# A change to a kernel

A Trainium2 kernel in raw Bass. Each change is traced through the code before it is run; then its result is given, and at the end why.

## The inputs

From the reference program:

~~~python
D_MODEL = 1024
BATCH = 1
SEQ = 512
DEPTH = 1
HEAD_DIM = 64
MOBA_HEADS = 8
MOBA_BLOCK = 256
MOBA_TOPK = 3
SWA_Q_HEADS = 8
SWA_KV_HEADS = 2
SWA_WINDOW = 128
N_REL_BUCKETS = 32
REL_MAX_DISTANCE = 2048
D_FF = 4 * D_MODEL
Q_CHUNK = 128
NORM_EPS = 1e-6
MOBA_WIDTH = MOBA_HEADS * HEAD_DIM
SWA_Q_WIDTH = SWA_Q_HEADS * HEAD_DIM
SWA_KV_WIDTH = SWA_KV_HEADS * HEAD_DIM
N_ATTN_HEADS = MOBA_HEADS + SWA_Q_HEADS
IN_WIDTH = 3 * MOBA_WIDTH + SWA_Q_WIDTH + 2 * SWA_KV_WIDTH + 2 * D_MODEL
kernel_name = "hybrid_moba_swa_gated_block"
_drawn_inputs = setup_inputs
def setup_inputs(seed: int = 0) -> dict:
    key = jax.random.key(seed)
    ks = jax.random.split(key, 20)
    f32 = jnp.float32
    nrm = lambda k, shape, s: jax.random.normal(k, shape, f32) * s
    return {
        "x": nrm(ks[0], (BATCH, SEQ, D_MODEL), 1.0),
        "rel_bias": nrm(ks[1], (N_REL_BUCKETS, N_ATTN_HEADS), 0.5),
        "g_mix": 1.0 + nrm(ks[2], (DEPTH, D_MODEL), 0.02),
        "w_in": nrm(ks[3], (DEPTH, D_MODEL, IN_WIDTH), D_MODEL ** -0.5),
        "b_gate": nrm(ks[4], (DEPTH, 2 * D_MODEL), 0.02),
        "q_norm_a": 1.0 + nrm(ks[5], (DEPTH, HEAD_DIM), 0.02),
        "k_norm_a": 1.0 + nrm(ks[6], (DEPTH, HEAD_DIM), 0.02),
        "q_norm_b": 1.0 + nrm(ks[7], (DEPTH, HEAD_DIM), 0.02),
        "k_norm_b": 1.0 + nrm(ks[8], (DEPTH, HEAD_DIM), 0.02),
        "sinks": nrm(ks[9], (DEPTH, SWA_Q_HEADS), 0.5),
        "w_branch_a": nrm(ks[10], (DEPTH, MOBA_WIDTH, D_MODEL), MOBA_WIDTH ** -0.5),
        "w_branch_b": nrm(ks[11], (DEPTH, SWA_Q_WIDTH, D_MODEL), SWA_Q_WIDTH ** -0.5),
        "w_out": nrm(ks[12], (DEPTH, D_MODEL, D_MODEL), D_MODEL ** -0.5),
        "g_ffn": 1.0 + nrm(ks[13], (DEPTH, D_MODEL), 0.02),
        "w_ff1": nrm(ks[14], (DEPTH, D_MODEL, D_FF), D_MODEL ** -0.5),
        "w_ff2": nrm(ks[15], (DEPTH, D_FF, D_MODEL), D_FF ** -0.5),
    }
def setup_inputs(seed=0):
    import zlib
    import numpy as np
    out = dict(_drawn_inputs(seed))
    spreads = {}
    factors = {'g_mix': 8.0,
     'b_gate': 8.0,
     'q_norm_a': 8.0,
     'k_norm_a': 8.0,
     'q_norm_b': 8.0,
     'k_norm_b': 8.0,
     'sinks': 29.841,
     'g_ffn': 8.669}
    for name, (base, spread) in spreads.items():
        noise = np.random.default_rng([zlib.crc32(name.encode()), seed]).standard_normal(out[name].shape)
        drawn = base * np.exp(spread * noise) if base else spread * noise
        out[name] = __import__('jax').numpy.asarray(drawn.astype(out[name].dtype))
    for name, factor in factors.items():
        out[name] = (out[name] * factor).astype(out[name].dtype)
    return out
~~~

## The kernel

This version passes the check below. Parts that the changes do not touch are left out, as marked.

~~~python
import numpy as np
import concourse.bass as bass
from concourse import mybir
from contextlib import ExitStack
D, S, HD, DFF = 1024, 512, 64, 4096
P = 128
KT = D // P
QT = S // P
NBUCKET, MAXDIST, WINDOW = 32, 2048, 128
EPS = 1e-6
MASK = -1e30
NH = 16
KV_B, V_B = 0, 5
N_QKV, N_GATE, N_BRANCH, N_OUT = 18, 16, 8, 8
G_GATE = N_QKV
G_BRANCH = G_GATE + N_GATE
G_OUT = G_BRANCH + N_BRANCH
G_FF = G_OUT + N_OUT
CHUNKS = 4
PER_CHUNK = 16
N_SLABS = G_FF + CHUNKS * PER_CHUNK
LATE = G_BRANCH + 2
LOOP_FROM = LATE + 2
RAW, WS = 4, 2
FIRST = 2
N_REST = KT // FIRST - 1
WARM_UP = 10
QKV_KIND = ["k", "q", "q", "q", "q", "v"] + ["k", "q"] * 4 + ["v"] * 4
QKV_TILE = [0, 1, 2, 3, 4, 0] + [5, 9, 6, 10, 7, 11, 8, 12] + [1, 2, 3, 4]
K_SLAB = {t: g for g, t in enumerate(QKV_TILE) if QKV_KIND[g] == "k"}
Y_B, Y_A = 1, 9
C_MIX, C_FFN, C_BGATE, C_NORM, C_SINK, N_PAR = 0, 8, 16, 32, 36, 44
T_A, T_B, N_TAB = 0, 640, 1024
STEPS = 4 * NH // 2
def norm_column(slab):
    return C_NORM + (0 if slab < V_B else 2) + (QKV_KIND[slab] == "q")
def build(nc, x_t, slabs, params, table, onehot, tab_dram, out):
    F32, R = mybir.dt.float32, mybir.dt.float32r
    ALU, ACT = mybir.AluOpType, mybir.ActivationFunctionType
    ctx = ExitStack()
    with ctx:
        def sb(name, shape, dt):
            return ctx.enter_context(nc.sbuf_tensor(name, shape, dt))
        def sem(name):
            return ctx.enter_context(nc.semaphore(name))
        w_raw = sb("w_raw", [P, RAW, D], F32)
        w_hi, w_lo = sb("w_hi", [P, WS, D], R), sb("w_lo", [P, WS, D], R)
        x_hi, x_lo = sb("x_hi", [P, KT, S], R), sb("x_lo", [P, KT, S], R)
        qk_hi, qk_lo = sb("qk_hi", [P, 13, S], R), sb("qk_lo", [P, 13, S], R)
        v_parts = sb("v_parts", [P, 5, QT, 4, HD], R)
# ... lines 51 to 62 left out
        bank = [ctx.enter_context(nc.psum_tensor(f"bank{i}", [P, 512], F32)) for i in range(8)]
# ... lines 64 to 74 left out
        tmp_a, tmp_b = probs[:, 0, :], probs[:, 1, :]
        arrived = [sem(f"slab_arrived{i}") for i in range(RAW)]
        x_arrived = [sem(f"x_arrived{i}") for i in range(KT)]
        par_arrived = sem("par_arrived")
        tab_arrived = sem("tab_arrived")
# ... lines 80 to 84 left out
        w_hi_ready, w_lo_ready = sem("w_hi_ready"), sem("w_lo_ready")
        slab_done = sem("slab_done")
        acc_read = sem("acc_read")
        x_hi_ready, x_lo_ready = sem("x_hi_ready"), sem("x_lo_ready")
        xsq_ready, xsum_ready = sem("xsq_ready"), sem("xsum_ready")
        first_arrived = [sem("first_arrived0"), sem("first_arrived1")]
        first_ready = sem("first_ready")
        rest_ready = sem("rest_ready")
# ... lines 93 to 108 left out
        m_hi_ready, m_lo_ready = sem("m_hi_ready"), sem("m_lo_ready")
        x2_arrived = [sem(f"x2_arrived{i}") for i in range(KT)]
        x1_hi_ready, x1_lo_ready = sem("x1_hi_ready"), sem("x1_lo_ready")
        x1sq_ready, x1sum_ready = sem("x1sq_ready"), sem("x1sum_ready")
# ... lines 113 to 117 left out
        def qk_count(slab):
            return sum(kind != "v" for kind in QKV_KIND[:slab])
        def v_count(slab):
            return sum(kind == "v" for kind in QKV_KIND[:slab])
        def read(g):
            return g - N_QKV + 1
        def acc(g):
            return bank[{3: 5, 4: 6, 5: 7}.get(g, g % 3)]
        N_QK, N_V = qk_count(N_QKV), v_count(N_QKV)
        def key_tiles(i, qt):
            return QT - 1 - qt, min(2, qt + 1) if i < 8 else qt + 1
        HEADS = [slice(0, HD), slice(HD, P)]
        def units(step):
            p, qt = step // QT, QT - 1 - step % QT
            return [(2 * step + e, 2 * p + e, e, qt) for e in range(2)]
        def slot(u):
            return (u % 4) ^ 2
        def reversed_tiles(i, qt):
            k0, nk = key_tiles(i, qt)
            return slice(P * k0, P * (k0 + nk))
        def q_tile(i):
            return (1 + i // 2) if i < 8 else (Y_A + i // 2 - 4)
        def k_tile(i):
            return 0 if i < 8 else 5 + i // 2 - 4
        def y_tile(p):
            return (Y_B + p) if p < 4 else (Y_A + p - 4)
        def branch_banks(n):
            return (bank[3], bank[1]) if n % 2 else (bank[0], bank[4])
        def y_bank(e):
            return bank[2] if e else bank[7]
        def y_part(i):
            return store[0:HD, 14 + i % 2, :] if i < NH - 4 else bias_m[0:HD, i % 2, :]
        HALF_TOKENS = [slice(0, S // 2), slice(S // 2, S)]
        block = ctx.enter_context(nc.Block())
        @block.sync
        def _(sp):
            def load_slab(g):
                if g >= RAW:
                    if g < RAW + 2:
                        sp.wait_ge(first_ready, g - RAW + 1)
                    if g > RAW:
                        sp.wait_ge(w_lo_ready, g - RAW)
                    else:
                        sp.wait_ge(rest_ready, N_REST)
                sp.dma_start(w_raw[:, g % RAW, :], slabs[g]).then_inc(arrived[g % RAW], 16)
            def load_first(g):
                sp.dma_start(w_raw[:, g, 0:FIRST * P], slabs[g][:, 0:FIRST * P]).then_inc(first_arrived[g], 16)
            def load_rest(g):
                sp.dma_start(w_raw[:, g, FIRST * P:D], slabs[g][:, FIRST * P:D]).then_inc(arrived[g], 16)
            def load_bias(i):
                if i >= 4:
                    sp.wait_ge(max_ready, 8 * (i // 2 - 1))
                else:
                    sp.wait_ge(tab_stored, 16)
                at, n = (T_B, 2 * P) if i < 8 else (T_A, S)
                src = bass.AP(tensor=tab_dram.tensor, offset=i * N_TAB + at, ap=[[1, P], [1, n]])
                sp.dma_start(bias_m[:, i % 4, 0:n], src).then_inc(bias_arrived[i % 4], 16)
            sp.dma_start(par[:, :], params).then_inc(par_arrived, 16)
            for k in range(KT):
                sp.dma_start(store[:, k, :], x_t[k]).then_inc(x_arrived[k], 16)
                if k == 0:
                    load_first(0)
                if k == 1:
                    load_rest(0)
            load_first(1)
            load_rest(1)
            sp.dma_start(hot, onehot).then_inc(tab_arrived, 16)
            sp.dma_start(tabw[0:NBUCKET, :], table).then_inc(tab_arrived, 16)
            for g in range(2, G_FF):
                if g == 14:
                    sp.wait_ge(tab_copied, 2)
                    sp.dma_start(tab_dram, tab).then_inc(tab_stored, 16)
                if g == 16:
                    for i in range(4):
                        load_bias(i)
                if g >= G_GATE + 7 and (g - G_GATE - 3) % 2 == 0 and g - G_GATE - 3 < NH:
                    load_bias(g - G_GATE - 3)
                    load_bias(g - G_GATE - 2)
                if G_BRANCH + 6 <= g < G_OUT + 6:
                    n = g - G_BRANCH - 6
                    sp.wait_ge(acc_read, read(G_BRANCH + n))
                    sp.dma_start(store[:, n, :], x_t[n]).then_inc(x2_arrived[n], 16)
                load_slab(g)
            with sp.Fori(0, CHUNKS) as c:
                for k in range(PER_CHUNK):
                    g = sp.snap(c * PER_CHUNK + (G_FF + k))
                    sp.wait_ge(w_lo_ready, c * PER_CHUNK + (G_FF + k - RAW))
                    sp.dma_start(w_raw[:, (G_FF + k) % RAW, :],
                                 slabs[bass.ds(g, 1)].rearrange("a p n -> (a p) n")
                                 ).then_inc(arrived[(G_FF + k) % RAW], 16)
            for n in range(KT - 1):
                sp.wait_ge(out_ready, n + 1)
                sp.dma_start(out[n], store[:, 8 + n, :]).then_inc(out_stored, 16)
            for h, part in enumerate(HALF_TOKENS):
                sp.wait_ge(out_ready, KT + h)
                sp.dma_start(out[KT - 1][:, part], store[:, 8 + KT - 1, part]).then_inc(out_stored, 16)
            sp.wait_ge(out_stored, 16 * (KT + 1))
        @block.gpsimd
        def _(pool):
            pool.memset(ident[:, :], 0.0).then_inc(ident_ready, 1)
            pool.wait_ge(ident_ready, 1)
            pool.affine_select(out=ident[:, :], in_=ident[:, :], compare_op=ALU.not_equal, fill=1.0,
                               base=0, pattern=[[-1, P]], channel_multiplier=1).then_inc(ident_ready, 1)
            def split_lo(g, count):
                pool.wait_ge(w_hi_ready, count)
                pool.tensor_tensor(w_lo[:, g % WS, :], w_raw[:, g % RAW, :],
                                   w_hi[:, g % WS, :].bitcast(F32), ALU.subtract).then_inc(w_lo_ready, 1)
            for g in range(2):
                pool.wait_ge(w_hi_ready, 2 * g + 2)
                for k in range(FIRST, KT, FIRST):
                    part = slice(P * k, P * (k + FIRST))
                    pool.tensor_tensor(w_lo[:, g, part], w_raw[:, g, part], w_hi[:, g, part].bitcast(F32),
                                       ALU.subtract).then_inc(w_lo_ready if g and k + FIRST == KT else rest_ready, 1)
            def qk_split_lo(g):
                t, n = QKV_TILE[g], qk_count(g)
                pool.wait_ge(qk_hi_ready, n + 1)
                pool.tensor_tensor(qk_lo[:, t, :], pre[n % 2], qk_hi[:, t, :].bitcast(F32),
                                   ALU.subtract).then_inc(qk_lo_ready, 1)
            def normalise(step):
                for u, i, e, qt in units(step):
                    n = P * key_tiles(i, qt)[1]
                    pool.wait_ge(rec_ready, step + 1)
                    pool.tensor_scalar(probs[:, u % 4, 0:n], probs[:, u % 4, 0:n], rec[:, u % 8:u % 8 + 1], 1.0,
                                       ALU.mult, ALU.mult).then_inc(probs_ready, 1)
            def y_lo(p):
                pool.wait_ge(y_hi_ready, p + 1)
                pool.tensor_tensor(qk_lo[:, y_tile(p), :], y_both[:, :], qk_hi[:, y_tile(p), :].bitcast(F32),
                                   ALU.subtract).then_inc(y_lo_ready, 1)
            for s in range(2, G_GATE + 2):
                split_lo(s, s + 3)
                g = s - 4 if s <= V_B + 3 else s - 3
                if 0 <= g < N_QKV and QKV_KIND[g] != "v":
                    qk_split_lo(g)
            for step in range(STEPS + 1):
                if step >= 1:
                    normalise(step - 1)
                if step >= 3 and step % 2:
                    s = G_GATE + 2 + (step - 3) // 2
                    split_lo(s, s + 3)
                if step >= 8 and step % 4 == 0:
                    y_lo(step // 4 - 2)
            split_lo(G_BRANCH + 1, G_BRANCH + 4)
            split_lo(LATE + 1, LATE + 4)
            with pool.Fori(0, (N_SLABS - LOOP_FROM) // RAW) as c:
                for k in range(RAW):
                    split_lo(LOOP_FROM + k, c * RAW + (LOOP_FROM + k + 3))
        @block.scalar
        def _(act):
            def split_hi(g, c=None):
                at = 0 if c is None else c * PER_CHUNK
                act.wait_ge(arrived[g % RAW], 16 * (g // RAW + 1) + (0 if c is None else c * (16 * PER_CHUNK // RAW)))
                if g >= WS:
                    act.wait_ge(slab_done, at + (g - WS + 1))
                act.activation(w_hi[:, g % WS, :], w_raw[:, g % RAW, :], ACT.Copy).then_inc(w_hi_ready, 1)
            def hi_part(g, part, loaded):
                act.wait_ge(loaded, 16)
                act.activation(w_hi[:, g, part], w_raw[:, g, part], ACT.Copy).then_inc(w_hi_ready, 1)
            act.preload_act_table_set("natural_log_exp_and_others")
            act.wait_ge(par_arrived, 16)
            for k in range(KT):
                if k == 1:
                    hi_part(0, slice(0, FIRST * P), first_arrived[0])
                if k == 2:
                    hi_part(0, slice(FIRST * P, D), arrived[0])
                act.wait_ge(x_arrived[k], 16)
                act.activation(x_hi[:, k, :], store[:, k, :], ACT.Copy,
                               scale=par[:, C_MIX + k:C_MIX + k + 1]).then_inc(x_hi_ready, 1)
            hi_part(1, slice(0, FIRST * P), first_arrived[1])
            hi_part(1, slice(FIRST * P, D), arrived[1])
            for k in range(KT):
                if k == 3:
                    split_hi(2)
                if k > 4:
                    act.wait_ge(xsum_ready, k - 4)
                act.activation(xsq[k % 4] if k else x_sum, store[:, k, :], ACT.Square).then_inc(xsq_ready, 1)
            def qkv_square(g):
                if QKV_KIND[g] != "v":
                    n = qk_count(g)
                    act.wait_ge(slab_done, g + 1)
                    if n:
                        act.wait_ge(sq_lo_ready, n)
                        act.wait_ge(ss_done, n)
                    act.activation(sq_hi, acc(g)[:, :], ACT.Square).then_inc(sq_ready, 1)
                    act.activation(sq, acc(g)[:, :], ACT.Square).then_inc(sq_ready, 1)
            def power(out_, square, in_, ready, count):
                act.activation(out_, in_, ACT.Ln).then_inc(ready, 1)
                act.wait_ge(ready, count - 2)
                act.activation(out_, out_, ACT.Exp, scale=-0.5).then_inc(ready, 1)
                act.wait_ge(ready, count - 1)
                act.activation(square, out_, ACT.Square).then_inc(ready, 1)
            def qkv_hi(g):
                t = QKV_TILE[g]
                if QKV_KIND[g] != "v":
                    act.wait_ge(pre_ready, qk_count(g) + 1)
                    n = qk_count(g) % 2
                    act.activation(qk_hi[:, t, :], pre[n], ACT.Copy).then_inc(qk_hi_ready, 1)
                else:
                    act.wait_ge(vt_done, v_count(g) + 1)
                    act.activation(v_parts[:, t, :, 0::2, :],
                                   bank[5][:, :].rearrange("p (t e d) -> p t e d", t=QT, e=2),
                                   ACT.Copy).then_inc(v_hi_ready, 1)
            def qkv_root(g):
                if QKV_KIND[g] != "v":
                    n = qk_count(g)
                    act.wait_ge(ss_read, n + 1)
                    if n:
                        act.wait_ge(fix_ready, 2 * n)
                    power(root, root_sq, mean_sq, root_ready, 3 * n + 3)
            for g in range(N_QKV):
                if g and QKV_KIND[g - 1] == "v":
                    qkv_hi(g - 1)
                if g == 1:
                    split_hi(3)
                if g == 2:
                    qkv_square(3)
                elif g not in (3, 4, 7):
                    qkv_square(g)
                if g in (2, 3, 5):
# ... lines 336 to 368 left out
            def probs_t_hi(step):
                for u, i, e, qt in units(step):
                    keys = reversed_tiles(i, qt)
                    act.wait_ge(pt_done, u + 1)
                    act.activation(pt_hi[:, slot(u), keys], bank[5 + e][:, keys], ACT.Copy).then_inc(pt_hi_ready, 1)
            def gate(n):
                for j in (n, 8 + n):
                    act.wait_ge(acc_read, read(G_GATE + j))
                    act.activation(store[:, j, :], store[:, j, :], ACT.Sigmoid,
                                   bias=par[:, C_BGATE + j:C_BGATE + j + 1]).then_inc(gate_ready, 1)
            def y_parts(p):
                for i in (2 * p, 2 * p + 1):
                    act.wait_ge(pv_done, i + 1)
                    if p:
                        act.wait_ge(y_sum_ready, i - 1)
                    act.activation(y_part(i), y_bank(i % 2)[HD:P, :], ACT.Copy).then_inc(y_part_ready, 1)
            def y_hi(p):
                act.wait_ge(y_sum_ready, 2 * p + 2)
                act.activation(qk_hi[:, y_tile(p), :], y_both[:, :], ACT.Copy).then_inc(y_hi_ready, 1)
# ... lines 388 to 406 left out
            for n in range(N_BRANCH):
# ... lines 408 to 410 left out
                act.wait_ge(m_ready, n + 1)
                act.activation(x_hi[:, n, :], tmp_a, ACT.Copy).then_inc(m_hi_ready, 1)
            for n in range(N_OUT):
                act.wait_ge(acc_read, read(G_OUT + n))
# ... lines 415 to 419 left out
                act.activation((tmp_a, tmp_b)[n % 2] if n else r_all[:, :], store[:, n, :],
                               ACT.Square).then_inc(x1sq_ready, 1)
            def up(j, c, last=False):
                g = G_FF + j
                at = c * PER_CHUNK
                act.wait_ge(slab_done, at + (g + 1))
                act.activation(tmp_a, bank[g % 2][:, :], ACT.Relu).then_inc(relu_ready, 1)
                if isinstance(c, int):
                    split_hi(g + 2 + c * PER_CHUNK)
                else:
                    split_hi(g + 2, c)
                act.wait_ge(acc_read, at + read(g))
                act.activation(x_hi[:, j, :], tmp_b, ACT.Copy).then_inc(u_hi_ready, 1)
            act.wait_ge(x1sum_ready, N_OUT - 1)
            with act.Fori(0, CHUNKS - 1) as c:
# ... lines 435 to 441 left out
                split_hi(N_SLABS - 8 + n + 2)
        @block.vector
        def _(dve):
            dve.memset(ones[:, :], 1.0 / D).then_inc(const_ready, 1)
            for a in range(2):
                for b in range(2):
                    last = dve.memset(head_ones[HD * a:HD * (a + 1), HD * b:HD * (b + 1)].bitcast(F32),
                                      1.0 / HD if a == b else 0.0)
            last.then_inc(const_ready, 1)
            dve.memset(tabw[NBUCKET:NBUCKET + 1, :], MASK).then_inc(const_ready, 1)
            dve.wait_ge(par_arrived, 16)
            for a in (1, 3):
                col = par[:, C_NORM + a:C_NORM + a + 1]
                dve.tensor_scalar(col, col, HD ** -0.5, None, ALU.mult).then_inc(par_ready, 1)
            sinks = par[:, C_SINK:C_SINK + 8]
            dve.tensor_scalar(sinks, sinks, -1.0, None, ALU.mult).then_inc(par_ready, 1)
            def split_first(g):
                part = slice(0, FIRST * P)
                dve.wait_ge(w_hi_ready, 2 * g + 1)
                dve.tensor_tensor(w_lo[:, g, part], w_raw[:, g, part], w_hi[:, g, part].bitcast(F32),
                                  ALU.subtract).then_inc(first_ready, 1)
            for k in range(KT):
                if k == 1:
                    split_first(0)
                dve.wait_ge(x_hi_ready, k + 1)
                dve.scalar_tensor_tensor(out=x_lo[:, k, :], in0=store[:, k, :],
                                         scalar=par[:, C_MIX + k:C_MIX + k + 1],
                                         in1=x_hi[:, k, :].bitcast(F32), op0=ALU.mult,
                                         op1=ALU.subtract).then_inc(x_lo_ready, 1)
            split_first(1)
            for k in range(1, KT):
                dve.wait_ge(xsq_ready, k + 1)
                if k > 1:
                    dve.wait_ge(xsum_ready, k - 1)
                dve.tensor_tensor(x_sum, x_sum, xsq[k % 4], ALU.add).then_inc(xsum_ready, 1)
            def refine(out_, root_, square, x, ready, count):
                dve.scalar_tensor_tensor(out=out_, in0=square, scalar=-0.5, in1=x, op0=ALU.mult,
                                         op1=ALU.mult).then_inc(ready, 1)
                dve.wait_ge(ready, count - 1)
                dve.scalar_tensor_tensor(out=out_, in0=out_, scalar=1.5, in1=root_, op0=ALU.add,
                                         op1=ALU.mult).then_inc(ready, 1)
            def qk_split_squares(g):
                if QKV_KIND[g] != "v":
                    n = qk_count(g)
                    dve.wait_ge(sq_ready, 2 * n + 2)
                    if n:
                        dve.wait_ge(ss_done, n)
                    dve.tensor_tensor(sq_lo, sq, sq_hi.bitcast(F32), ALU.subtract).then_inc(sq_lo_ready, 1)
            def qk_mean(g):
                if QKV_KIND[g] != "v":
                    n = qk_count(g)
                    dve.wait_ge(ss_done, n + 1)
                    if n == 0:
                        dve.wait_ge(ms_done, 1)
                        dve.tensor_scalar(r_inv_sq, bank[6][:, :], EPS, None, ALU.add).then_inc(ms_ready, 1)
                        dve.wait_ge(ms_ready, 1)
                    else:
                        dve.wait_ge(fix_ready, 2 * n)
                    dve.scalar_tensor_tensor(out=mean_sq, in0=r_inv_sq, scalar=EPS, in1=bank[3 + n % 2][:, :],
                                             op0=ALU.mult, op1=ALU.add).then_inc(ss_read, 1)
            def qk_refine(g):
                if QKV_KIND[g] != "v":
                    n = qk_count(g)
                    dve.wait_ge(root_ready, 3 * n + 3)
                    if n:
                        dve.wait_ge(pre_ready, n)
                    refine(fix, root, root_sq, mean_sq, fix_ready, 2 * n + 2)
            def qk_norm(g):
                if QKV_KIND[g] != "v":
                    n = qk_count(g)
                    dve.wait_ge(fix_ready, 2 * n + 2)
                    if n >= 2:
                        dve.wait_ge(qk_lo_ready, n - 1)
                    dve.wait_ge(par_ready, 2)
                    c = norm_column(g)
                    to = pre[n % 2][:, ::-1] if QKV_KIND[g] == "k" else pre[n % 2]
                    dve.scalar_tensor_tensor(out=to, in0=acc(g)[:, :], scalar=par[:, c:c + 1],
                                             in1=fix, op0=ALU.mult, op1=ALU.mult).then_inc(pre_ready, 1)
            def v_scale(g):
                if QKV_KIND[g] == "v":
                    n = v_count(g)
                    dve.wait_ge(slab_done, g + 1)
                    dve.wait_ge(r_ready, 2)
                    if n:
                        dve.wait_ge(v_lo_ready, n)
                    dve.tensor_tensor(pre_v[:, ::-1], acc(g)[:, :], r_all[:, :], ALU.mult).then_inc(pre_v_ready, 1)
            def v_split_lo(g):
                if QKV_KIND[g] == "v":
                    t = QKV_TILE[g]
                    dve.wait_ge(v_hi_ready, v_count(g) + 1)
                    dve.tensor_tensor(v_parts[:, t, :, 1::2, :],
                                      bank[5][:, :].rearrange("p (t e d) -> p t e d", t=QT, e=2),
                                      v_parts[:, t, :, 0::2, :].bitcast(F32),
                                      ALU.subtract).then_inc(v_lo_ready, 1)
            for g in range(N_QKV):
                if g and QKV_KIND[g - 1] == "v":
# ... lines 538 to 555 left out
            def scores_max(u, i, e, qt):
                n = P * key_tiles(i, qt)[1]
                dve.wait_ge(scores_done, u + 1)
                if qt == QT - 1:
                    dve.wait_ge(bias_arrived[i % 4], 16 * (i // 4 + 1))
                if u >= 4:
                    dve.wait_ge(pt_done, u - 3)
                dve.tensor_tensor_reduce(
                    out=probs[:, u % 4, 0:n], in0=bank[3 + e][:, 0:n], in1=bias_m[:, i % 4, 0:n],
                    scale=-1.0, scalar=par[:, C_SINK + i:C_SINK + i + 1] if i < 8 else 3e38,
                    op0=ALU.add, op1=ALU.min, accum_out=neg[:, u % 8:u % 8 + 1]).then_inc(max_ready, 1)
            def reciprocals(step):
                dve.wait_ge(exp_ready, 2 * step + 2)
                c = 2 * step % 8
                dve.reciprocal(rec[:, c:c + 2], den[:, c:c + 2]).then_inc(rec_ready, 1)
            def probs_t_lo(u, i, e, qt):
                keys = reversed_tiles(i, qt)
                dve.wait_ge(pt_hi_ready, u + 1)
                dve.tensor_tensor(pt_lo[:, slot(u), keys], bank[5 + e][:, keys], pt_hi[:, slot(u), keys].bitcast(F32),
                                  ALU.subtract).then_inc(pt_lo_ready, 1)
            def gate_scale(j):
                dve.wait_ge(slab_done, G_GATE + j + 1)
                dve.tensor_tensor(store[:, j, :], bank[j % 2][:, :], r_all[:, :],
                                  ALU.mult).then_inc(acc_read, 1)
            def y_sums(p):
                for i in (2 * p, 2 * p + 1):
                    dve.wait_ge(y_part_ready, i + 1)
                    if p:
                        dve.wait_ge(y_lo_ready, p)
                    dve.tensor_tensor(y_both[HEADS[i % 2], :], y_bank(i % 2)[0:HD, :], y_part(i),
                                      ALU.add).then_inc(y_sum_ready, 1)
            def y_lo(p):
                dve.wait_ge(y_hi_ready, p + 1)
                dve.tensor_tensor(qk_lo[:, y_tile(p), :], y_both[:, :], qk_hi[:, y_tile(p), :].bitcast(F32),
                                  ALU.subtract).then_inc(y_lo_ready, 1)
            dve.wait_ge(par_ready, 3)
            for step in range(STEPS + 2):
# ... lines 593 to 607 left out
            for n in range(N_BRANCH):
                g = G_BRANCH + n
                dve.wait_ge(slab_done, g + 1)
                dve.wait_ge(gate_ready, 2 * n + 2)
                if n:
# ... lines 613 to 617 left out
                if g + 2 == LATE:
                    dve.wait_ge(w_hi_ready, LATE + 3)
                    dve.wait_ge(w_lo_ready, LATE - 1)
                    dve.tensor_tensor(w_lo[:, LATE % WS, :], w_raw[:, LATE % RAW, :],
                                      w_hi[:, LATE % WS, :].bitcast(F32), ALU.subtract).then_inc(w_lo_ready, 1)
                dve.wait_ge(part_ready, n + 1)
                dve.wait_ge(acc_read, read(g))
                dve.tensor_tensor(tmp_a, tmp_a, tmp_b, ALU.add).then_inc(m_ready, 1)
                dve.wait_ge(m_hi_ready, n + 1)
                dve.tensor_tensor(x_lo[:, n, :], tmp_a, x_hi[:, n, :].bitcast(F32),
                                  ALU.subtract).then_inc(m_lo_ready, 1)
            for n in range(N_OUT):
                g = G_OUT + n
                dve.wait_ge(slab_done, g + 1)
                dve.wait_ge(x2_arrived[n], 16)
                dve.tensor_tensor(store[:, n, :], bank[5 + n % 2][:, :], store[:, n, :],
# ... lines 634 to 636 left out
                dve.scalar_tensor_tensor(out=qk_lo[:, n, :], in0=store[:, n, :],
                                         scalar=par[:, C_FFN + n:C_FFN + n + 1],
                                         in1=qk_hi[:, n, :].bitcast(F32), op0=ALU.mult,
                                         op1=ALU.subtract).then_inc(x1_lo_ready, 1)
                if n:
                    dve.wait_ge(x1sq_ready, n + 1)
# ... lines 643 to 646 left out
            def up(j, c):
                g = G_FF + j
                dve.wait_ge(relu_ready, c * 8 + (j + 1))
                if j:
                    dve.wait_ge(u_lo_ready, c * 8 + j)
                dve.tensor_tensor(tmp_b, tmp_a, tmp_a, ALU.mult).then_inc(acc_read, 1)
                dve.wait_ge(u_hi_ready, c * 8 + (j + 1))
                dve.tensor_tensor(x_lo[:, j, :], tmp_b, x_hi[:, j, :].bitcast(F32),
                                  ALU.subtract).then_inc(u_lo_ready, 1)
            with dve.Fori(0, CHUNKS - 1) as c:
                for j in range(8):
                    up(j, c)
                for n in range(8):
                    g = G_FF + 8 + n
                    dve.wait_ge(slab_done, c * PER_CHUNK + (g + 1))
                    dve.tensor_tensor(store[:, 8 + n, :], bank[g % 2][:, :], store[:, 8 + n, :],
                                      ALU.add).then_inc(acc_read, 1)
# ... lines 664 to 669 left out
            for n in range(8):
# ... lines 671 to 677 left out
                for h, part in enumerate(HALF_TOKENS if n == 7 else [slice(0, S)]):
                    if n < 7 or h:
                        dve.wait_ge(slab_done, g + 1)
                    else:
                        dve.wait_ge(half_done, 1)
                    if n:
                        dve.wait_ge(out_ready, n)
                    dve.tensor_tensor(tmp_a[:, part], bank[2 if h else g % 2][:, part], r_all[:, part],
                                      ALU.mult).then_inc(acc_read, 1)
                    dve.wait_ge(acc_read, read(g) + h)
                    dve.tensor_tensor(o[:, part], tmp_a[:, part], o[:, part], ALU.add).then_inc(out_ready, 1)
        @block.tensor
        def _(pe):
            def products(out_, pairs, start, stop):
                last = None
                for a, (wh, wl, xh, xl) in enumerate(pairs):
                    first, end = start and a == 0, stop and a == len(pairs) - 1
                    pe.matmul(out_, wh, xh, start=first, stop=False)
                    pe.matmul(out_, wh, xl, start=False, stop=False)
                    last = pe.matmul(out_, wl, xh, start=False, stop=end)
                return last
            def weight(g, kt):
                c = slice(P * kt, P * kt + P)
                return w_hi[:, g % WS, c], w_lo[:, g % WS, c]
            def slab_part(g, acc, moving, kts, start=True, stop=True):
                return products(acc[:, :], [weight(g, kt) + moving(kt) for kt in kts], start, stop)
            def from_x(kt):
                return x_hi[:, kt, :], x_lo[:, kt, :]
            def from_qk(kt):
                return qk_hi[:, kt, :], qk_lo[:, kt, :]
            def head_norm_sum(g):
                n = qk_count(g)
                pe.wait_ge(sq_lo_ready, n + 1)
                if n >= 2:
                    pe.wait_ge(ss_read, n - 1)
                o = bank[3 + n % 2][:, :]
                pe.matmul(o, head_ones, sq_hi, start=True, stop=False)
                pe.matmul(o, head_ones, sq_lo, start=False, stop=True).then_inc(ss_done, 1)
            def v_transpose(g):
                pe.wait_ge(pre_v_ready, v_count(g) + 1)
                if v_count(g):
                    pe.wait_ge(v_lo_ready, v_count(g))
                for t in range(QT):
                    last = pe.transpose(bank[5][:, P * t:P * t + P], pre_v[:, P * t:P * t + P], ident[:, :])
                last.then_inc(vt_done, 1)
            def after(g):
                if QKV_KIND[g] == "v":
                    v_transpose(g)
                else:
                    head_norm_sum(g)
            def qkv_read(g):
                if QKV_KIND[g] == "v":
                    pe.wait_ge(pre_v_ready, v_count(g) + 1)
                else:
                    pe.wait_ge(pre_ready, qk_count(g) + 1)
            def mean_square(total, out_):
                return pe.matmul(out_[:, :], ones[:, :].to_broadcast([P, P]), total, start=True, stop=True)
            pe.wait_ge(const_ready, 1)
            for _ in range(WARM_UP):
                pe.matmul(bank[7][:, 0:P], ones[:, :].to_broadcast([P, P]), ones[:, :].to_broadcast([P, P]), start=True, stop=True)
            pe.wait_ge(const_ready, 3)
            pe.wait_ge(ident_ready, 2)
            AFTER = {2: 7, 3: 6, 4: 5, 5: 6, 6: 7, 7: 7, 8: 5, 9: 4, 10: 4, 11: 4, 12: 4, 13: 4, 14: 4}
            for g in range(N_QKV):
                if g > 1:
                    pe.wait_ge(w_lo_ready, g)
                if g > 8:
                    qkv_read(g - 3)
                elif g > 5:
                    qkv_read(g - 6)
                if g == 4:
                    pe.wait_ge(ms_ready, 1)
                for kt in range(KT):
                    if g < 2:
                        if kt < FIRST:
                            pe.wait_ge(first_ready, g + 1)
                        elif g and kt >= KT - FIRST:
                            pe.wait_ge(w_lo_ready, 1)
                        else:
                            pe.wait_ge(rest_ready, N_REST * g + kt // FIRST)
                    if g == 0:
                        pe.wait_ge(x_lo_ready, kt + 1)
                    last = slab_part(g, acc(g), from_x, [kt], kt == 0, kt == KT - 1)
                    if g == 2 and kt == 2:
                        pe.wait_ge(xsum_ready, KT - 1)
                        mean_square(x_sum, bank[6]).then_inc(ms_done, 1)
                        after(0)
                    if g == 8 and kt == 6:
                        pe.wait_ge(tab_arrived, 32)
                        qkv_read(4)
                        qkv_read(5)
                        pe.matmul(bank[7][0:NH, :], tabw, hot[:, 0:S], start=True, stop=True)
                        pe.matmul(bank[6][0:NH, :], tabw, hot[:, S:N_TAB], start=True,
                                  stop=True).then_inc(tab_done, 1)
                    if g == V_B + 1 and kt == 5:
                        qkv_read(3)
                    if g >= 2 and kt == AFTER.get(g, 3 if QKV_KIND[g - 1] != "v" else 5):
                        after(g - 1)
                last.then_inc(slab_done, 1)
            def scores(step):
                if step:
                    pe.wait_ge(max_ready, 2 * step)
                for a in range(3):
                    for u, i, e, qt in units(step):
                        k0, nk = key_tiles(i, qt)
                        q = (qk_lo if a == 1 else qk_hi)[HEADS[e], q_tile(i), P * qt:P * qt + P]
                        k = (qk_lo if a == 2 else qk_hi)[HEADS[e], k_tile(i), P * k0:P * (k0 + nk)]
                        last = pe.matmul(bank[3 + e][:, 0:P * nk], q, k, start=(a == 0), stop=(a == 2))
                        if a == 2:
                            last.then_inc(scores_done, 1)
            def probs_transpose(step):
                for u, i, e, qt in units(step):
                    pe.wait_ge(probs_ready, u + 1)
                    if u >= 2:
                        pe.wait_ge(pt_lo_ready, u - 1)
                    k0, nk = key_tiles(i, qt)
                    for j in range(nk):
                        r = P * (k0 + j)
                        last = pe.transpose(bank[5 + e][:, r:r + P], probs[:, u % 4, P * j:P * j + P], ident[:, :])
                    last.then_inc(pt_done, 1)
            def values(step):
                for (u, i, e, high), (_, _, _, low) in zip(units(step - 1), units(step)):
                    pe.wait_ge(pt_lo_ready, u + 3)
                    if high == QT - 1 and i >= 2:
                        pe.wait_ge(y_sum_ready, i - 1)
                    v = 0 if i < 8 else 1 + i // 2 - 4
                    of = {qt: set(range(key_tiles(i, qt)[0], sum(key_tiles(i, qt)))) for qt in (low, high)}
                    shared = sorted(of[low] & of[high])
                    work = [(r, low, 2) for r in shared] + [(r, qt, 1) for qt in (low, high)
                                                            for r in sorted(of[qt] - set(shared))]
                    for r, qt, count in work:
                        at = e if qt == low else e + 2
                        slots, qs = slice(at, at + 2 * count - 1, 2), slice(P * qt, P * (qt + count))
                        keys = slice(P * r, P * r + P)
                        both = v_parts[:, v, r, 2 * e:2 * e + 2, :].rearrange("p a d -> p (a d)")
                        pe.matmul(y_bank(e)[:, qs], both, pt_hi[:, slots, keys],
                                  start=(count == 2 and r == shared[0]), stop=False, skip_group_check=True)
                        last = pe.matmul(y_bank(e)[0:HD, qs], v_parts[:, v, r, 2 * e, :], pt_lo[:, slots, keys],
                                         start=False, stop=((r, qt, count) == work[-1]), skip_group_check=True)
                    if low == 0:
                        last.then_inc(pv_done, 1)
            def gate_part(j, kts, stop):
                g = G_GATE + j
                if kts[0] == 0:
                    pe.wait_ge(w_lo_ready, g)
                    if j < 2:
                        qkv_read(g - 3)
                    else:
                        pe.wait_ge(acc_read, read(g - 2))
                last = slab_part(g, bank[j % 2], from_x, kts, kts[0] == 0, stop)
                if stop:
                    last.then_inc(slab_done, 1)
            pe.wait_ge(qk_lo_ready, N_QK)
            for step in range(STEPS):
# ... lines 832 to 842 left out
            def branch_b(n, kts=(0, 1, 2, 3)):
                g = G_BRANCH + n
                if kts[0] == 0:
                    pe.wait_ge(w_lo_ready, g)
                    if n == 0:
                        pe.wait_ge(acc_read, read(g - 2))
                    elif n == 1:
                        pe.wait_ge(max_ready, 2 * STEPS)
                    else:
                        pe.wait_ge(acc_read, read(g - 2))
                slab_part(g, branch_banks(n)[0], lambda kt: from_qk(Y_B + kt), kts, kts[0] == 0, kts[-1] == 3)
            def branch_a(n, kts):
                last = slab_part(G_BRANCH + n, branch_banks(n)[1], lambda kt: from_qk(Y_A + kt - 4), kts,
                                 kts[0] == 4, kts[-1] == 7)
                if kts[-1] == 7:
                    last.then_inc(slab_done, 1)
            probs_transpose(STEPS - 2)
            branch_b(0)
# ... lines 861 to 874 left out
            for n in range(N_OUT):
                g = G_OUT + n
                pe.wait_ge(w_lo_ready, g)
                if n >= 2:
                    pe.wait_ge(acc_read, read(g - 2))
                for kt in range(KT):
                    if n == 0:
                        pe.wait_ge(m_lo_ready, kt + 1)
                    last = slab_part(g, bank[5 + n % 2], from_x, [kt], kt == 0, kt == KT - 1)
                last.then_inc(slab_done, 1)
            def feed_forward(c, last_chunk=False):
                at = c * PER_CHUNK
                for j in range(8):
                    g = G_FF + j
                    pe.wait_ge(w_lo_ready, at + g)
                    pe.wait_ge(acc_read, at + read(g - 2))
                    for kt in range(KT):
                        if j == 0:
                            pe.wait_ge(x1_lo_ready, kt + 1)
                        last = slab_part(g, bank[g % 2], from_qk, [kt], kt == 0, kt == KT - 1)
                    last.then_inc(slab_done, 1)
                for n in range(8):
                    g = G_FF + 8 + n
                    pe.wait_ge(w_lo_ready, at + g)
                    pe.wait_ge(acc_read, at + read(g - 2))
                    if last_chunk and n == 7:
# ... lines 901 to 905 left out
                    for kt in range(KT):
                        if n == 0:
                            pe.wait_ge(u_lo_ready, c * 8 + (kt + 1))
                        last = slab_part(g, bank[g % 2], from_x, [kt], kt == 0, kt == KT - 1)
                    last.then_inc(slab_done, 1)
            with pe.Fori(0, CHUNKS - 1) as c:
                feed_forward(c)
# ... lines 913 to 915 left out
def rel_bucket(n):
    n = np.maximum(n, 0)
    exact = NBUCKET // 2
    nf = np.maximum(n, 1).astype(np.float32)
    large = exact + (np.log(nf / np.float32(exact)) / np.float32(np.log(MAXDIST / exact))
                     * np.float32(NBUCKET - exact)).astype(np.int32)
    return np.where(n < exact, n, np.minimum(large, NBUCKET - 1))
def distance_onehot():
    hot = np.zeros((NBUCKET + 1, N_TAB), np.float32)
    for at, n, limit in ((T_A, T_B, S), (T_B, N_TAB - T_B, WINDOW)):
        d = np.arange(n) - (P - 1)
        row = np.where((d >= 0) & (d < limit), rel_bucket(d), NBUCKET)
        hot[row, at + np.arange(n)] = 1.0
    return hot
def as_slabs(w):
    n = w.shape[1] // P
    return w.reshape(KT, P, n, P).transpose(2, 1, 0, 3).reshape(n, P, D)
def kernel(**inputs):
# ... lines 934 to 949 left out
    slabs = np.concatenate([as_slabs(w_qkv), as_slabs(w_branch), as_slabs(a["w_out"][0]),
                            np.concatenate([ff1, ff2], axis=1).reshape(CHUNKS * PER_CHUNK, P, D)])
    def columns(v):
        return v.reshape(-1, P).T
    def twice(v):
        return np.tile(v.reshape(-1, 1), (2, 1))
    params = np.concatenate(
        [columns(a["g_mix"]), columns(a["g_ffn"]), columns(a["b_gate"]), twice(a["k_norm_b"]),
         twice(a["q_norm_b"]), twice(a["k_norm_a"]), twice(a["q_norm_a"]),
         np.tile(a["sinks"].reshape(1, 8)[:, order_b], (P, 1))], axis=1)
# ... lines 960 to 967 left out
    aps = [nc.dram_tensor(k, v.shape, F32, kind="ExternalInput").ap() for k, v in arrays.items()]
    tab_dram = nc.dram_tensor("tab_dram", (NH, N_TAB), F32, kind="Internal").ap()
    out = nc.dram_tensor("out", (KT, P, S), F32, kind="ExternalOutput").ap()
# ... lines 971 to 974 left out
~~~

## The check

Each version is built for the chip and then run in the instruction-level simulator with its race detector on. The run must end, and the outputs must be finite and agree with the reference within bounds. A version can fail by a data race, a semaphore race, a deadlock, NaN or inf, wrong values, a read of memory that it has not written, or a refusal by the build. The simulator fills memory that was never written with NaN and refuses most reads of bytes that still belong to an earlier tile. The race detector takes semaphore waits and drains, with what follows from them, as order. Queue order serves between TensorE's matmuls and transposes, except in the row-tile case below; on another engine it does not order a compute instruction's write after an earlier compute instruction's read, whatever the distance. It also counts as data races, when nothing orders them, two engines on one PSUM bank and 32-partition quadrant, reads included; two matmuls from different row tiles of one tiling mode into one bank and quadrant; and two Pool instructions in which different Q7 cores both read or both write the same 16 partitions, the cores being counted from each operand's start partition. A wait on an engine's compute instruction covers its earlier compute instructions. Most reads of SBUF or PSUM bytes last written under another tensor's name are refused, padding included.

## Change 1, to the kernel above

~~~diff
--- before.py
+++ after.py
@@ -23,7 +23,6 @@
 LOOP_FROM = LATE + 2
 RAW, WS = 4, 2
 FIRST = 2
-N_REST = KT // FIRST - 1
 WARM_UP = 10
 QKV_KIND = ["k", "q", "q", "q", "q", "v"] + ["k", "q"] * 4 + ["v"] * 4
 QKV_TILE = [0, 1, 2, 3, 4, 0] + [5, 9, 6, 10, 7, 11, 8, 12] + [1, 2, 3, 4]
@@ -148,6 +147,10 @@
         def y_part(i):
             return store[0:HD, 14 + i % 2, :] if i < NH - 4 else bias_m[0:HD, i % 2, :]
         HALF_TOKENS = [slice(0, S // 2), slice(S // 2, S)]
+        def load_first(engine, g):
+            engine.dma_start(w_raw[:, g, 0:FIRST * P], slabs[g][:, 0:FIRST * P]).then_inc(first_arrived[g], 16)
+        def load_rest(engine, g):
+            engine.dma_start(w_raw[:, g, FIRST * P:D], slabs[g][:, FIRST * P:D]).then_inc(arrived[g], 16)
         block = ctx.enter_context(nc.Block())
         @block.sync
         def _(sp):
@@ -158,12 +161,8 @@
                     if g > RAW:
                         sp.wait_ge(w_lo_ready, g - RAW)
                     else:
-                        sp.wait_ge(rest_ready, N_REST)
+                        sp.wait_ge(rest_ready, 1)
                 sp.dma_start(w_raw[:, g % RAW, :], slabs[g]).then_inc(arrived[g % RAW], 16)
-            def load_first(g):
-                sp.dma_start(w_raw[:, g, 0:FIRST * P], slabs[g][:, 0:FIRST * P]).then_inc(first_arrived[g], 16)
-            def load_rest(g):
-                sp.dma_start(w_raw[:, g, FIRST * P:D], slabs[g][:, FIRST * P:D]).then_inc(arrived[g], 16)
             def load_bias(i):
                 if i >= 4:
                     sp.wait_ge(max_ready, 8 * (i // 2 - 1))
@@ -175,12 +174,8 @@
             sp.dma_start(par[:, :], params).then_inc(par_arrived, 16)
             for k in range(KT):
                 sp.dma_start(store[:, k, :], x_t[k]).then_inc(x_arrived[k], 16)
-                if k == 0:
-                    load_first(0)
-                if k == 1:
-                    load_rest(0)
-            load_first(1)
-            load_rest(1)
+            load_first(sp, 1)
+            load_rest(sp, 1)
             sp.dma_start(hot, onehot).then_inc(tab_arrived, 16)
             sp.dma_start(tabw[0:NBUCKET, :], table).then_inc(tab_arrived, 16)
             for g in range(2, G_FF):
@@ -222,12 +217,6 @@
                 pool.wait_ge(w_hi_ready, count)
                 pool.tensor_tensor(w_lo[:, g % WS, :], w_raw[:, g % RAW, :],
                                    w_hi[:, g % WS, :].bitcast(F32), ALU.subtract).then_inc(w_lo_ready, 1)
-            for g in range(2):
-                pool.wait_ge(w_hi_ready, 2 * g + 2)
-                for k in range(FIRST, KT, FIRST):
-                    part = slice(P * k, P * (k + FIRST))
-                    pool.tensor_tensor(w_lo[:, g, part], w_raw[:, g, part], w_hi[:, g, part].bitcast(F32),
-                                       ALU.subtract).then_inc(w_lo_ready if g and k + FIRST == KT else rest_ready, 1)
             def qk_split_lo(g):
                 t, n = QKV_TILE[g], qk_count(g)
                 pool.wait_ge(qk_hi_ready, n + 1)
@@ -272,6 +261,8 @@
             def hi_part(g, part, loaded):
                 act.wait_ge(loaded, 16)
                 act.activation(w_hi[:, g, part], w_raw[:, g, part], ACT.Copy).then_inc(w_hi_ready, 1)
+            load_first(act, 0)
+            load_rest(act, 0)
             act.preload_act_table_set("natural_log_exp_and_others")
             act.wait_ge(par_arrived, 16)
             for k in range(KT):
@@ -460,15 +451,23 @@
                 dve.wait_ge(w_hi_ready, 2 * g + 1)
                 dve.tensor_tensor(w_lo[:, g, part], w_raw[:, g, part], w_hi[:, g, part].bitcast(F32),
                                   ALU.subtract).then_inc(first_ready, 1)
+            def split_rest(g):
+                part = slice(FIRST * P, D)
+                dve.wait_ge(w_hi_ready, 2 * g + 2)
+                dve.tensor_tensor(w_lo[:, g, part], w_raw[:, g, part], w_hi[:, g, part].bitcast(F32),
+                                  ALU.subtract).then_inc(w_lo_ready if g else rest_ready, 1)
             for k in range(KT):
                 if k == 1:
                     split_first(0)
+                if k == 2:
+                    split_rest(0)
                 dve.wait_ge(x_hi_ready, k + 1)
                 dve.scalar_tensor_tensor(out=x_lo[:, k, :], in0=store[:, k, :],
                                          scalar=par[:, C_MIX + k:C_MIX + k + 1],
                                          in1=x_hi[:, k, :].bitcast(F32), op0=ALU.mult,
                                          op1=ALU.subtract).then_inc(x_lo_ready, 1)
             split_first(1)
+            split_rest(1)
             for k in range(1, KT):
                 dve.wait_ge(xsq_ready, k + 1)
                 if k > 1:
@@ -738,6 +737,22 @@
             pe.wait_ge(const_ready, 3)
             pe.wait_ge(ident_ready, 2)
             AFTER = {2: 7, 3: 6, 4: 5, 5: 6, 6: 7, 7: 7, 8: 5, 9: 4, 10: 4, 11: 4, 12: 4, 13: 4, 14: 4}
+            def low_x(kt, stop):
+                pe.wait_ge(x_lo_ready, kt + 1)
+                return pe.matmul(acc(0)[:, :], weight(0, kt)[0], x_lo[:, kt, :], start=False, stop=stop)
+            for kt in range(KT):
+                high, low = weight(0, kt)
+                pe.wait_ge(w_hi_ready, 1 if kt < FIRST else 2)
+                pe.wait_ge(x_hi_ready, kt + 1)
+                pe.matmul(acc(0)[:, :], high, x_hi[:, kt, :], start=(kt == 0), stop=False)
+                if kt < FIRST:
+                    pe.wait_ge(first_ready, 1)
+                else:
+                    pe.wait_ge(rest_ready, 1)
+                pe.matmul(acc(0)[:, :], low, x_hi[:, kt, :], start=False, stop=False)
+                if kt:
+                    low_x(kt - 1, False)
+            low_x(KT - 1, True).then_inc(slab_done, 1)
             for g in range(N_QKV):
                 if g > 1:
                     pe.wait_ge(w_lo_ready, g)
@@ -747,16 +762,14 @@
                     qkv_read(g - 6)
                 if g == 4:
                     pe.wait_ge(ms_ready, 1)
+                if g == 0:
+                    continue
                 for kt in range(KT):
-                    if g < 2:
+                    if g == 1:
                         if kt < FIRST:
-                            pe.wait_ge(first_ready, g + 1)
-                        elif g and kt >= KT - FIRST:
+                            pe.wait_ge(first_ready, 2)
+                        else:
                             pe.wait_ge(w_lo_ready, 1)
-                        else:
-                            pe.wait_ge(rest_ready, N_REST * g + kt // FIRST)
-                    if g == 0:
-                        pe.wait_ge(x_lo_ready, kt + 1)
                     last = slab_part(g, acc(g), from_x, [kt], kt == 0, kt == KT - 1)
                     if g == 2 and kt == 2:
                         pe.wait_ge(xsum_ready, KT - 1)
~~~

### Trace

**Step 1. The diff, hunk by hunk.**
- `N_REST` goes. It was 8 // 2 - 1 = 3.
- `load_first` and `load_rest` become helpers taking an engine. They touch `w_raw`, `first_arrived` and `arrived`.
- `load_slab(4)` waits for `rest_ready` 1 instead of 3.
- SP issues only slab 1's two parts. Slab 0's parts leave SP.
- Pool loses its loop over slabs 0 and 1, which wrote `w_lo` columns 256:1024 and incremented `rest_ready` five times and `w_lo_ready` once.
- ACT issues slab 0's two DMAs at its start.
- DVE gains `split_rest(0)` at k == 2 (`rest_ready`) and `split_rest(1)` after `split_first(1)` (`w_lo_ready`).
- PE gets a separate slab 0 loop into `acc(0)`, bank 0, with new waits on `w_hi_ready` and `x_hi_ready`.
- In the PE main loop g == 0 is skipped, and g == 1 waits `first_ready` 2, then `w_lo_ready` 1.

**Step 2. Do the DMAs from ACT deliver slab 0 before it is read?** `load_first(act, 0)` fills `w_raw[:, 0, 0:256]` and raises `first_arrived[0]` to 16. `load_rest` fills 256:1024 and raises `arrived[0]` to 16. `hi_part` waits 16 on the matching semaphore. The Trainium skill's DMA page says that only the full 16 means all data landed, and each semaphore has one DMA in flight here. Slab 4 is the next user of `arrived[0]`; it is issued after `first_ready` 1 and `rest_ready` 1, which follow `w_hi_ready` 1 and 2, hence both arrivals. That count cannot mix. ACT may start DMAs through the hardware path.

**Step 3. Can the start deadlock?** ACT: x_hi[0], hi_part(0, first) → `w_hi_ready` 1, x_hi[1], hi_part(0, rest) → 2, x_hi[2] to x_hi[7], then slab 1's parts → 3 and 4. None of these waits on PE or DVE. DVE: x_lo[0], `split_first(0)` waits 1, x_lo[1], `split_rest(0)` waits 2, x_lo[2] to x_lo[7], `split_first(1)` waits 3, `split_rest(1)` waits 4. All can be met, so no cycle exists.

**Step 4. The PE loop for slab 0.** kt = 0: `w_hi_ready` 1, `x_hi_ready` 1, start=True on high × x_hi; then `first_ready` 1 and low × x_hi. kt = 1 adds `low_x(0)` after `x_lo_ready` 1. kt = 2: `w_hi_ready` 2, `x_hi_ready` 3, then `rest_ready` 1, then `low_x(1)`. kt = 7 ends with `low_x(6)`, and `low_x(7, True)` follows with `x_lo_ready` 8. That makes 8 × 3 = 24 matmuls, one start and one stop, the same products as `slab_part`. Bank 0 is not touched by warm-up, which uses bank 7. Each low read at kt ≥ 2 follows `split_rest(0)`. `slab_done` becomes 1 after the last matmul.

**Step 5. Is slab 4's load safe over `w_raw[:, 0]`?** Readers are ACT's two copies and DVE's two subtractions. `first_ready` 1 and `rest_ready` 1 come from those DVE instructions, each of which waited for its ACT copy. `sp.wait_ge(rest_ready, 1)` closes it: `rest_ready` has one increment in all.

**Step 6. DVE operands.** `split_rest(1)` reads `w_raw` and `w_hi` over 768 columns and writes `w_lo`, all SBUF from partition 0. The bytes of `w_hi[:, 1, 256:1024]` come from ACT, counted at `w_hi_ready` 4. The operands are legal and written.

**Step 7. Who can satisfy `pe.wait_ge(w_lo_ready, 1)`?** The intended increment is DVE's `split_rest(1)`. Pool now begins with `split_lo(2, 5)`: it waits `w_hi_ready` 5, writes `w_lo[:, 0, :]` and also increments `w_lo_ready`. Before the change slab 1's increment was on Pool, ahead of slab 2's. Now the two come from different engines. Is Pool's increment ordered behind DVE's?

**Step 8. Follow the chain behind Pool's increment.** `w_hi_ready` 5 is ACT's `split_hi(2)`, which waits `arrived[2]` 16 and `slab_done` 1. `slab_done` 1 is `low_x(7)`, which waits `x_lo_ready` 8, `first_ready` 1, `rest_ready` 1 and `w_hi_ready` 2. DVE issues `split_first(1)` and `split_rest(1)` after x_lo[7], so `x_lo_ready` 8 does not cover them. ACT before `split_hi(2)` does squares k = 0, 1, 2, and its wait on `xsum_ready` starts only at k = 5. `arrived[2]` belongs to slab 2's load, which has no wait. Nothing here includes `split_rest(1)`.

In the other direction, `split_rest(1)` waits `w_hi_ready` 4 only, so it is not ordered before Pool's increment. The two increments are unordered.

**Step 9. What the open order means.** If Pool's increment lands first, `w_lo_ready` is 1 while `w_lo[:, 1, 256:1024]` may still be being written. PE for g = 1 passes `first_ready` 2 and then `w_lo_ready` 1 and would read those bytes at kt = 2. `load_slab(5)` has the same exposure: it waits `first_ready` 2 and `w_lo_ready` 1, then overwrites `w_raw[:, 1, :]`, which `split_rest(1)` reads. So both waits for 1 can be met by either engine's increment.

The same kernel's DVE split of slab LATE has `dve.wait_ge(w_lo_ready, LATE - 1)` before its increment; `split_rest(1)` and Pool's `split_lo(2, 5)` have no such mutual wait.

**Step 10. Likely schedule.** After `w_hi_ready` 4, DVE needs one subtraction of 768 columns. Pool's must follow three squares, a 1024-column copy and its own slower two-input subtraction. DVE's increment normally lands first, so values would normally be right. The damage is in the order proof, not necessarily in the numbers of one run.

**Step 11. Later counts.** PE for g = 2 waits `w_lo_ready` 2, which needs both increments, since Pool's third, `split_lo(3, 6)`, needs `split_hi(3)` and thus `slab_done` 2, after slab 1. Totals remain g for slab g. Slab 1 writes `acc(1)` = bank 1, and slab 3 is mapped to bank 5, so the skipped g = 0 body disturbs no bank rotation. `x_lo` reads in slab 1 follow PE's earlier wait of 8. These close.

**Step 12. Weighing.** Deadlock, operand legality, slab 0's values and slab 4's reload close by printed waits. The one fault is `w_lo_ready`: DVE's increment for slab 1 and Pool's for slab 2 are unordered, and two waits for 1 can be met by either. The possible overlap on `w_lo[:, 1]` or `w_raw[:, 1]` follows only from that ambiguity and an unlikely schedule. The forecast is therefore a semaphore race report on `w_lo_ready`, with a data race as the second choice.

Verdict before the run: it fails with a semaphore race (chance of passing: 10 in 100).

### Result

The version failed with a semaphore race.

~~~text
SemaphoreRace: Pool (I-383) increments semaphore 124:w_lo_ready from 1 to 2 and is not ordered after SP (I-72)'s wait for it >= 1, which can be met by DVE (I-1777) (incremented it to 1) and also by this update: on hardware the wait may pass after either.
~~~

## Trying a fix

Steps 7 to 9 found this: the Pool update in the message is `split_lo(2, 5)`, the DVE one `split_rest(1)`, and SP's wait for 1 is the one in `load_slab(5)`. Pool needs a wait for `w_lo_ready` 1 before its first subtraction; that serves SP's and PE's waits alike.

~~~diff
--- before.py
+++ after.py
@@ -233,4 +233,5 @@
                 pool.tensor_tensor(qk_lo[:, y_tile(p), :], y_both[:, :], qk_hi[:, y_tile(p), :].bitcast(F32),
                                    ALU.subtract).then_inc(y_lo_ready, 1)
+            pool.wait_ge(w_lo_ready, 1)
             for s in range(2, G_GATE + 2):
                 split_lo(s, s + 3)
~~~

Only DVE can meet Pool's new wait, because every Pool increment of `w_lo_ready` stands behind it. Each is then ordered after the increment that SP and PE count, which makes their waits for 1 safe. No count changes. `split_rest(1)` needs only ACT's first four `w_hi_ready` increments, none dependent on Pool, so no cycle arises. What remains is a fault in left-out lines or one hidden behind the first report. Chance of passing: 91 in 100.

The patched version passed the check.

The pass confirms that the report is gone and that Pool's new wait can be met; the patched version was not run on a chip. It cures the fault: `pool.wait_ge(w_lo_ready, 1)` puts Pool's later increments behind DVE's `split_rest(1)`. It gives up a possible overlap of that subtraction with Pool's `split_lo(2, 5)`. Change 1's other hunks were not tested alone.

## Why change 1 failed

The rule: a wait for a count must not be open to an update that is ordered neither after the wait nor after the increments that the wait counted. Before change 1 both increments were Pool's, in program order.

A chip is exposed too (not run): if Pool's increment lands first, SP may overwrite `w_raw[:, 1, :]` and PE may read `w_lo[:, 1, 256:1024]` before DVE has finished.

The trace in hindsight. Step 8 decided it by showing that `split_rest(1)` lies outside the chain behind Pool's increment; step 9 found SP's wait. For the other direction, step 8's wait for `w_hi_ready` 4 shows that `split_rest(1)` is not ordered after Pool's increment; the step writes "before", which does not follow from that wait but from the paragraph above it. Two details of step 11 are wrong. "Pool's third, `split_lo(3, 6)`" is Pool's second increment of `w_lo_ready`. And `slab_done` 2 alone does not prove that both increments are in, because PE's wait for 1 in slab 1 was itself open. The conclusion holds through another wait: ACT reaches `split_hi(3)` after its wait for `xsum_ready` 3, which DVE raises after `split_rest(1)`. Step 10's schedule is an estimate, but the message agrees that DVE raised the count first in the run, and the open order is reported even then. The possible overlap of data was not seen in a run.

To carry over. To check when one of a counting semaphore's increments moves to another engine is each wait on it: an increment that the wait does not count, but that could meet it in place of one that it counts, must be ordered after the wait or after the increments that it counts, while increments that no wait tells apart need no order. Follow the later increment's waits back; an engine's earlier progress, such as `x_lo_ready` 8, does not cover what it issues afterwards.
